# A change to a kernel

A Trainium2 kernel in Tile. Each change is traced through the code before it is run; then its result is given, and at the end why.

## The inputs

From the reference program:

~~~python
D_MODEL = 2048
BATCH = 1
SEQ = 256
DEPTH = 2
CHUNK = 64
Q_BLOCK = 128
EPS = 1e-6
N_BRANCH = 3
BRANCH_WIDTH = D_MODEL // 2
A_NOPE = 128
A_ROPE = 64
A_V = 128
A_HEADS = BRANCH_WIDTH // A_V
A_Q_RANK = D_MODEL // 4
A_KV_RANK = D_MODEL // 8
A_ROPE_THETA = 10000.0
B_DK = 64
B_DV = 128
B_HEADS = BRANCH_WIDTH // B_DV
B_ROT = B_DK // 4
B_ROPE_THETA = 500000.0
C_DH = 128
C_HEADS = BRANCH_WIDTH // C_DH
C_LEFT_CHUNKS = 8
C_BAND = (C_LEFT_CHUNKS + 1) * CHUNK
C_REL_MAX = 128
C_N_REL = (CHUNK - 1) + C_REL_MAX + 1
IN_SPLITS = (A_Q_RANK, A_KV_RANK, A_ROPE, BRANCH_WIDTH,
             B_HEADS * 2 * B_DK, B_HEADS * 2 * B_DK, B_HEADS * B_DV, BRANCH_WIDTH,
             C_HEADS * C_DH, C_HEADS * C_DH, C_HEADS * C_DH, BRANCH_WIDTH,
             N_BRANCH * D_MODEL)
D_IN = sum(IN_SPLITS)
SPLIT_POINTS = tuple(int(v) for v in np.cumsum(IN_SPLITS)[:-1])
kernel_name = "hybrid_mla_diff_chunkband_block"
_drawn_inputs = setup_inputs
def setup_inputs(seed: int = 0) -> dict:
    key = jax.random.key(seed)
    ks = jax.random.split(key, 18)
    def nrm(k, shape, scale):
        return jax.random.normal(k, shape, jnp.float32) * scale
    def gain(k, shape):
        return 1.0 + 0.02 * jax.random.normal(k, shape, jnp.float32)
    return {
        "x": nrm(ks[0], (BATCH, SEQ, D_MODEL), 1.0),
        "g_pre": gain(ks[1], (DEPTH, D_MODEL)),
        "w_in": nrm(ks[2], (DEPTH, D_MODEL, D_IN), D_MODEL ** -0.5),
        "a_g_cq": gain(ks[3], (DEPTH, A_Q_RANK)),
        "a_g_ckv": gain(ks[4], (DEPTH, A_KV_RANK)),
        "a_w_uq": nrm(ks[5], (DEPTH, A_Q_RANK, A_HEADS * (A_NOPE + A_ROPE)), A_Q_RANK ** -0.5),
        "a_w_ukv": nrm(ks[6], (DEPTH, A_KV_RANK, A_HEADS * (A_NOPE + A_V)), A_KV_RANK ** -0.5),
        "a_g_q": gain(ks[7], (DEPTH, A_NOPE + A_ROPE)),
        "a_g_k": gain(ks[8], (DEPTH, A_NOPE + A_ROPE)),
        "b_g_q": gain(ks[9], (DEPTH, B_DK)),
        "b_g_k": gain(ks[10], (DEPTH, B_DK)),
        "b_lam": nrm(ks[11], (DEPTH, 4, B_DK), 0.1),
        "b_g_sub": gain(ks[12], (DEPTH, B_DV)),
        "c_g_q": gain(ks[13], (DEPTH, C_DH)),
        "c_g_k": gain(ks[14], (DEPTH, C_DH)),
        "c_rel_bias": nrm(ks[15], (DEPTH, C_HEADS, C_N_REL), 0.2),
        "w_branch": nrm(ks[16], (DEPTH, N_BRANCH, BRANCH_WIDTH, D_MODEL), BRANCH_WIDTH ** -0.5),
        "w_out": nrm(ks[17], (DEPTH, D_MODEL, D_MODEL), D_MODEL ** -0.5),
    }
def setup_inputs(seed=0):
    import zlib
    import numpy as np
    out = dict(_drawn_inputs(seed))
    spreads = {}
    factors = {'g_pre': 3.761,
     'a_g_cq': 8.0,
     'a_g_ckv': 8.0,
     'a_g_q': 8.0,
     'a_g_k': 8.0,
     'b_g_q': 7.198,
     'b_g_k': 6.957,
     'b_g_sub': 8.0,
     'c_g_q': 8.0,
     'c_g_k': 8.0,
     'c_rel_bias': 4.613}
    for name, (base, spread) in spreads.items():
        noise = np.random.default_rng([zlib.crc32(name.encode()), seed]).standard_normal(out[name].shape)
        drawn = base * np.exp(spread * noise) if base else spread * noise
        out[name] = jnp.asarray(drawn.astype(out[name].dtype))
    for name, factor in factors.items():
        out[name] = (out[name] * factor).astype(out[name].dtype)
    return out
~~~

## The kernel

This version passes the check below. Parts that the changes do not touch are left out, as marked.

~~~python
import math
from contextlib import ExitStack
import concourse.bass as bass
import concourse.tile as tile
from concourse import mybir
from concourse._compat import with_exitstack
F32 = mybir.dt.float32
F32R = mybir.dt.float32r
AF = mybir.ActivationFunctionType
ALU = mybir.AluOpType
AX = mybir.AxisListType
P = 128
DEPTH = 2
SEQ = 256
DM = 2048
NT = SEQ // P
KT = DM // P
BW = 1024
HH = 4
EPS = 1e-6
BIG = 1e30
CHUNK = 64
A_SCALE = (128 + 64) ** -0.5
B_SCALE = 64 ** -0.5
C_SCALE = 128 ** -0.5
G_PRE, G_CQ, G_CKV = 0, 16, 20
G_AQ, G_AK, G_BQ, G_BK, G_BSUB, G_CQH, G_CKH = 22, 23, 24, 25, 26, 27, 28
NCOL = 29
T_AQC, T_AQS, T_AKC, T_AKS = 0, 64, 128, 192
T_BQC, T_BQS, T_BKC, T_BKS = 256, 272, 288, 304
NTAB = 320
NROW = NTAB + 256
NB = 383
def stream_plan():
    order = []
    for l in range(DEPTH):
        def win(name, lo, n):
            order.append(("w_in", l, lo, DM, n))
        win("cq", 0, 512)
        win("ckv", 512, 320)
        win("az", 832, 512)
        win("az", 832 + 512, 512)
        order.append(("uq", l, 0, 512, 512))
        order.append(("uq", l, 1024, 512, 512))
        order.append(("ukv", l, 0, 256, 512))
        order.append(("ukv", l, 1024, 256, 512))
        order.append(("uq", l, 512, 512, 512))
        order.append(("ukv", l, 512, 256, 512))
        order.append(("ukv", l, 1536, 256, 512))
        qb = 1856
        for hf in range(2):
            for s in (1, 0, 2, 3):
                win("b", qb + s * BW + hf * 512, 512)
        gb = 1856 + 8 * BW
        for j in range(4):
            win("g", gb + j * 512, 512)
            order.append(("br0", l, j * 512, BW, 512))
        qc = 1856 + 4 * BW
        for hf in range(2):
            for s in (1, 0, 3, 2):
                win("c", qc + s * BW + hf * 512, 512)
        for n in (1, 2):
            for j in range(4):
                win("g", gb + n * DM + j * 512, 512)
                order.append((f"br{n}", l, j * 512, BW, 512))
        for j in range(4):
# ... lines 67 to 69 left out
def trunk_kernel(ctx: ExitStack, tc: tile.TileContext, x, xT, w, cols, rows, tab, bias, ident_d, out):
    nc = tc.nc
    const = ctx.enter_context(tc.tile_pool(name="const", bufs=1))
    lay = ctx.enter_context(tc.tile_pool(name="lay", bufs=1))
    xgp = ctx.enter_context(tc.tile_pool(name="xgp", bufs=1))
    att = ctx.enter_context(tc.tile_pool(name="att", bufs=5))
    zp = ctx.enter_context(tc.tile_pool(name="zp", bufs=4))
    bigp = ctx.enter_context(tc.tile_pool(name="bigp", bufs=1))
    wrp = ctx.enter_context(tc.tile_pool(name="wrp", bufs=4))
    wsp = ctx.enter_context(tc.tile_pool(name="wsp", bufs=3))
    natp = ctx.enter_context(tc.tile_pool(name="natp", bufs=3))
    wk = ctx.enter_context(tc.tile_pool(name="wk", bufs=2))
    sm = ctx.enter_context(tc.tile_pool(name="sm", bufs=3))
    dram = ctx.enter_context(tc.tile_pool(name="dram", bufs=1, space=bass.MemoryType.DRAM))
    ps_m = ctx.enter_context(tc.tile_pool(name="ps_m", bufs=4, space=bass.MemoryType.PSUM))
    ps_s = ctx.enter_context(tc.tile_pool(name="ps_s", bufs=2, space=bass.MemoryType.PSUM))
    ps_t = ctx.enter_context(tc.tile_pool(name="ps_t", bufs=2, space=bass.MemoryType.PSUM))
    def att_tile(name, dt=F32R, shape=(P, 2, HH, SEQ)):
        return att.tile(list(shape), dt, tag="att", name=name)
    wfirst = wrp.tile([P, 2, 512], F32, tag="wr", name="l0cq_r0")
# ... lines 90 to 92 left out
    colt = const.tile([P, DEPTH, NCOL], F32, name="colt")
# ... lines 94 to 97 left out
    ones = const.tile([P, 2], F32, name="ones")
    nc.gpsimd.memset(ones, 1.0)
    nc.scalar.activation(ones[:, 1:2], ones[:, 0:1], AF.Copy)
    ident = const.tile([P, P], F32, name="ident")
    nc.gpsimd.dma_start(ident, ident_d)
    mhalf = const.tile([P, 16], F32, name="mhalf")
    nc.gpsimd.memset(mhalf, -0.5)
    maskt = const.tile([P, SEQ], F32, name="maskt")
    nc.gpsimd.memset(maskt, 0.0)
    nc.gpsimd.memset(maskt[0:CHUNK, P + CHUNK:], BIG)
    cgain = const.tile([P, DEPTH, 8], F32, name="cgain")
    warm = xgp.tile([P, 512], F32R, tag="xl3", name="warm")
    nc.vector.memset(warm.bitcast(F32), 0.0)
    wps = ps_t.tile([P, 512], F32, tag="t", name="wps")
    for i in range(12):
        nc.tensor.matmul(wps, warm[:, :P], warm, start=True, stop=True)
    state = {"off": 0, "n": 0}
    due = []
    away = set()
    def later(n, fn):
        due.append((state["n"] + n, fn))
    def run_due():
        state["n"] += 1
        for x in [x for x in due if x[0] <= state["n"]]:
            due.remove(x)
            x[1]()
    def matunit(lhs, K, N, name, pre=None):
        ps = [ps_m.tile([P, 512], F32, tag="mm", name=f"{name}_p{t}") for t in range(NT)]
        nk = K // P
        for c in range(nk // 2):
            if pre is not None:
                pre(c)
            o = state["off"]
            wr = wrp.tile([P, 2, 512], F32, tag="wr", name=f"{name}_r{c}") if o else wfirst
            state["off"] += 2 * P * N
            src = w[o:o + 2 * P * N].rearrange("(p k n) -> p k n", p=P, k=2)
            wh = wsp.tile([P, 2, 512], F32R, tag="wh", name=f"{name}_h{c}")
            wl = wsp.tile([P, 2, 512], F32R, tag="wl", name=f"{name}_l{c}")
            for ks in ((slice(0, 1), slice(1, 2)) if o == 0 else (slice(0, 2),)):
                if o:
                    state["last"] = nc.sync.dma_start(wr[:, ks, :N], src[:, ks, :])
                state["cast"] = nc.scalar.copy(wh[:, ks, :N], wr[:, ks, :N])
                nc.vector.tensor_tensor(out=wl[:, ks, :N], in0=wr[:, ks, :N], in1=wh[:, ks, :N].bitcast(F32),
                                        op=ALU.subtract)
            run_due()
            for k2 in range(2):
                kt = 2 * c + k2
                h, lo = lhs(kt)
                for t in range(NT):
                    ts = slice(t * P, (t + 1) * P)
                    first, last = kt == 0, kt == nk - 1
                    nc.tensor.matmul(ps[t][:, :N], h[:, ts], wh[:, k2, :N], start=first, stop=False)
                    nc.tensor.matmul(ps[t][:, :N], h[:, ts], wl[:, k2, :N], start=False, stop=False)
                    nc.tensor.matmul(ps[t][:, :N], lo[:, ts], wh[:, k2, :N], start=False, stop=last)
        return ps
    def split(dh, dl, src, gain=None):
        if gain is None:
            nc.scalar.copy(dh, src)
            nc.vector.tensor_tensor(out=dl, in0=src, in1=dh.bitcast(F32), op=ALU.subtract)
        else:
            nc.scalar.activation(dh, src, AF.Copy, scale=gain)
            nc.vector.scalar_tensor_tensor(out=dl, in0=src, scalar=gain, in1=dh.bitcast(F32),
                                           op0=ALU.mult, op1=ALU.subtract)
    def split_stacked(d0, d1, src, gain=None):
        a, b = slice(0, 64), slice(64, P)
        for hi, lo, d in ((a, b, d0), (b, a, d1)):
            if gain is None:
                nc.scalar.copy(d[hi], src[hi])
                nc.vector.tensor_tensor(out=d[lo], in0=src[hi], in1=d[hi].bitcast(F32), op=ALU.subtract)
            else:
                nc.scalar.activation(d[hi], src[hi], AF.Copy, scale=gain[hi])
                nc.vector.scalar_tensor_tensor(out=d[lo], in0=src[hi], scalar=gain[hi],
                                               in1=d[hi].bitcast(F32), op0=ALU.mult, op1=ALU.subtract)
    def split_twice(d0, d1, l0, l1, src):
        a, b = slice(0, 64), slice(64, P)
        for hi, lo, d, dl in ((a, b, d0, l0), (b, a, d1, l1)):
            for o in (hi, lo):
                nc.scalar.copy(d[o], src[hi])
                nc.vector.tensor_tensor(out=dl[o], in0=src[hi], in1=d[hi].bitcast(F32), op=ALU.subtract)
    def to_transposed(src, nblk, dh, dl, gain, name, per_block=False, put=None):
        for b0 in range(0, nblk, 2):
            pt = ps_t.tile([P, 2, SEQ], F32, tag="t", name=f"{name}_t{b0}")
            for b in range(2):
                for t in range(NT):
                    nc.tensor.transpose(out=pt[:, b, t * P:(t + 1) * P],
                                        in_=src(t)[:, (b0 + b) * P:(b0 + b + 1) * P], identity=ident)
            if put is not None:
                put(slice(b0, b0 + 2), pt)
            elif per_block:
                for b in range(2):
                    split(dh[:, b0 + b, :], dl[:, b0 + b, :], pt[:, b, :], gain(b0 + b))
            else:
                split(dh[:, b0:b0 + 2, :], dl[:, b0:b0 + 2, :], pt, gain)
    def nat_pair(name):
        return natp.tile([P, NT, 512], F32, tag="nat", name=name)
    def bounce(src, name, at, then=None, dst=None):
        turned = zp.tile([P, NT, 4, HH, 32], F32, tag="z", name=f"{name}_tu")
        scr = dram.tile([NT, P, 4, 128], F32, name=f"{name}_scr")
        for t in range(NT):
            nc.vector.transpose(turned[:, t].rearrange("p j b c -> p b j c"), src[:, t, :])
        dst = src if dst is None else dst
        flat = dst.rearrange("p t f -> p (t f)")
        away.add(name)
        def write():
            with tc.issue_after(state["last"].ins):
                nc.sync.dma_start(scr.rearrange("t p j f -> p t (j f)"), turned.rearrange("p t j b c -> p t (j b c)"))
        def read():
            sv = scr.rearrange("t (i r) j f -> j r (t i) f", r=32)
            with tc.issue_after(state["last"].ins):
                for j in range(4):
                    nc.sync.dma_start(flat[32 * j:32 * j + 32].rearrange("p (q f) -> p q f", f=128), sv[j])
            if then is None:
                away.remove(name)
        def use():
            with tc.issue_after(state["cast"].ins):
                then(flat)
            away.remove(name)
        later(at[0], write)
        later(at[1], read)
        if then is not None:
            later(at[2], use)
        return flat
    def bounced(z, b=None):
        v = z.rearrange("p (q b c) -> p q b c", b=HH, c=32)
        return v if b is None else v[:, :, b, :]
    def as_bounced(d):
        if len(d.shape) == 2:
            return d.rearrange("p (q c) -> p q c", c=32)
        return d.rearrange("p b (q c) -> p q b c", c=32)
    def from_bounced(z, dh, dl, gain, per_block=False, put=None):
        if per_block:
            for b in range(HH):
                split(as_bounced(dh[:, b, :]), as_bounced(dl[:, b, :]), bounced(z, b), gain(b))
            return
        if gain is not None:
            nc.scalar.activation(z, z, AF.Copy, scale=gain)
        if put is not None:
            put(bounced(z), as_bounced)
        else:
            split(as_bounced(dh), as_bounced(dl), bounced(z))
    def rstd(ss, n, width, name):
        nc.gpsimd.tensor_scalar(out=ss, in0=ss, scalar1=1.0 / width, scalar2=EPS, op0=ALU.mult, op1=ALU.add)
        nc.gpsimd.tensor_tensor(out=ss, in0=ss, in1=mhalf[:, :n], op=ALU.pow)
    def qk_natural(ps, gs, rcol, name):
        ng = 512 // gs
        pair = nat_pair(f"{name}_n")
        nats = [pair[:, t, :] for t in range(NT)]
        for t in range(NT):
            nc.scalar.copy(nats[t], ps[t])
        ss = sm.tile([P, NT, 8], F32, tag="ss", name=f"{name}_ss")
        for t in range(NT):
            sq = wk.tile([P, 512], F32, tag="sq", name=f"{name}_sq{t}")
            if rcol is None:
                nc.scalar.activation(sq, nats[t], AF.Square)
            else:
                nc.scalar.activation(sq, nats[t], AF.Square, scale=rcol[:, t:t + 1])
            nc.vector.tensor_reduce(out=ss[:, t, :ng], in_=sq.rearrange("p (g d) -> p g d", g=ng),
                                    axis=AX.X, op=ALU.add)
        for t in range(NT):
            rstd(ss[:, t, :ng], ng, gs, name)
            if rcol is not None:
                nc.gpsimd.tensor_tensor(out=ss[:, t, :ng], in0=ss[:, t, :ng],
                                        in1=rcol[:, t:t + 1].to_broadcast([P, ng]), op=ALU.mult)
            nc.vector.tensor_tensor(out=nats[t].rearrange("p (g d) -> p g d", g=ng),
                                    in0=nats[t].rearrange("p (g d) -> p g d", g=ng),
                                    in1=ss[:, t, :ng].unsqueeze(2).to_broadcast([P, ng, gs]), op=ALU.mult)
        return pair
    def rope(dst, src, ctab, stab, ng, half, eng, name):
        shp = [P, ng, 2 * half]
        hb = [P, ng, half]
        t1 = wk.tile([P, 512], F32, tag="sq", name=f"{name}_a")
        t2 = wk.tile([P, 512], F32, tag="sq", name=f"{name}_b")
        v1 = t1[:, :ng * 2 * half].rearrange("p (g d) -> p g d", g=ng)
        v2 = t2[:, :ng * 2 * half].rearrange("p (g d) -> p g d", g=ng)
        eng.tensor_tensor(out=v1, in0=src, in1=ctab.unsqueeze(1).to_broadcast(shp), op=ALU.mult)
        eng.tensor_tensor(out=v2[:, :, :half], in0=src[:, :, half:],
                          in1=stab[:, :half].unsqueeze(1).to_broadcast(hb), op=ALU.mult)
        eng.tensor_tensor(out=v2[:, :, half:], in0=src[:, :, :half],
                          in1=stab[:, half:].unsqueeze(1).to_broadcast(hb), op=ALU.mult)
        eng.tensor_tensor(out=dst, in0=v1, in1=v2, op=ALU.add)
    def vsplit(ps, rcol, name):
        v = att_tile(f"{name}_v", shape=(P, 2, NT, 512))
        for t in range(NT):
            split(v[:, 0, t, :], v[:, 1, t, :], ps[t], None if rcol is None else rcol[:, t:t + 1])
        return v
    def silu_gate(ps, rcol, name):
        z = zp.tile([P, NT, 512], F32, tag="z", name=name)
        for t in range(NT):
            nc.scalar.activation(z[:, t, :], ps[t], AF.Silu, scale=rcol[:, t:t + 1])
        return z
    def scores(parts, name):
        s = ps_s.tile([P, 512], F32, tag="s", name=name)
        for i, (a, b, both) in enumerate(parts):
            last = i == len(parts) - 1
            if both:
                nc.tensor.matmul(s[:, 0:SEQ].rearrange("p (m k) -> p m k", m=2), a[:, 0:P], b[:, :, 0:P],
                                 start=i == 0, stop=last)
            else:
                nc.tensor.matmul(s[:, 0:P], a[:, 0:P], b[:, 0, 0:P], start=i == 0, stop=last)
        todo = [(a, b[:, m, :]) for a, b, both in parts for m in range(1 + both)]
        for i, (a, b) in enumerate(todo):
            nc.tensor.matmul(s[:, SEQ:], a[:, P:SEQ], b, start=i == 0, stop=i == len(todo) - 1)
        return s
    def softmax_exp(s, add, mx, sums, name):
        p = wk.tile([P, 384], F32, tag="p", name=name, bufs=3)
        low = wk.tile([P, P], F32, tag="low", name=f"{name}_low")
        nc.vector.tensor_tensor(out=low, in0=s[:, P:SEQ], in1=add(0), op=ALU.add)
        for t in range(NT):
            so = s[:, 0:P] if t == 0 else s[:, SEQ:]
            o = slice(0, P) if t == 0 else slice(P, 384)
            nc.vector.tensor_tensor_reduce(out=so, in0=so, in1=low if t == 0 else add(t), scale=1.0, scalar=3e38,
                                           op0=ALU.add, op1=ALU.min, accum_out=mx[:, t:t + 1])
            nc.scalar.activation(p[:, o], so, AF.Exp, bias=mx[:, t:t + 1], scale=-1.0,
                                 accum_out=sums[:, t:t + 1])
        return p
    def p_transposed(p, name):
        pt = ps_t.tile([P, 512], F32, tag="t", name=f"{name}_pt")
        for b in range(3):
            nc.tensor.transpose(out=pt[:, b * P:(b + 1) * P], in_=p[:, b * P:(b + 1) * P], identity=ident)
        pp = wk.tile([P, 2, 384], F32R, tag="pp", name=f"{name}_pp")
        split(pp[:, 0, :], pp[:, 1, :], pt[:, :384])
        return pp
    def attend(p, v, hl, name):
        pp = p_transposed(p, name)
        o = ps_t.tile([P, NT, 2, P], F32, tag="t", name=f"{name}_o")
# ... lines 323 to 330 left out
        low = wk.tile([P, NT, P], F32, tag="olow", name=f"{name}_low")
# ... lines 332 to 334 left out
    def attend_transposed(p, v, hl, name):
        pp = p_transposed(p, name)
        o = ps_t.tile([P, 512], F32, tag="t", name=f"{name}_o")
# ... lines 338 to 345 left out
        low = wk.tile([P, NT, P], F32, tag="olow", name=f"{name}_low")
        nc.scalar.copy(low[:, 0, :], o[:, SEQ:384])
        nc.vector.tensor_tensor(out=o[:, P:SEQ], in0=o[:, P:SEQ], in1=low[:, 0, :], op=ALU.add)
        return o
    def mask_add(t):
        return maskt[:, P:] if t == 0 else maskt
    def simple_half(z, parts, v, add, name):
        zt = z
        assert f"{name}zT" not in away
        for hl in range(HH):
            n = f"{name}{hl}"
            mx = sm.tile([P, NT], F32, tag="mx", name=f"{n}_mx")
            su = sm.tile([P, NT], F32, tag="su", name=f"{n}_su")
            s = scores(parts(hl), f"{n}_s")
            p = softmax_exp(s, add(hl), mx, su, f"{n}_e")
            nc.vector.reciprocal(su, su)
            for t in range(NT):
                pc = p[:, 0:P] if t == 0 else p[:, P:384]
                nc.scalar.activation(pc, pc, AF.Copy, scale=su[:, t:t + 1])
            o = attend_transposed(p, v, hl, n)
            zc = bounced(zt, hl)
            nc.vector.tensor_tensor(out=zc, in0=as_bounced(o[:, :SEQ]), in1=zc, op=ALU.mult)
        return zt
    def diff_half(z, parts, v, nlam, name):
        for hl in range(HH):
            n = f"{name}{hl}"
            mx = sm.tile([P, 2, NT], F32, tag="mx2", name=f"{n}_mx")
            su = sm.tile([P, 2, NT], F32, tag="su2", name=f"{n}_su")
            rs = sm.tile([P, 2, NT], F32, tag="rs2", name=f"{n}_rs")
            cc = sm.tile([P, NT], F32, tag="cc", name=f"{n}_cc")
            ps = []
            for m in range(2):
                s = scores(parts(hl, m), f"{n}_s{m}")
                ps.append(softmax_exp(s, mask_add, mx[:, m, :], su[:, m, :], f"{n}_e{m}"))
            nc.vector.reciprocal(rs, su)
            nc.vector.scalar_tensor_tensor(out=cc, in0=su[:, 0, :], scalar=nlam, in1=rs[:, 1, :],
                                           op0=ALU.mult, op1=ALU.mult)
            p0, p1 = ps
            for t in range(NT):
                o = slice(0, P) if t == 0 else slice(P, 384)
                nc.vector.scalar_tensor_tensor(out=p0[:, o], in0=p1[:, o], scalar=cc[:, t:t + 1], in1=p0[:, o],
                                               op0=ALU.mult, op1=ALU.add)
            o = attend(p0, v, hl, n)
            ss = sm.tile([P, NT], F32, tag="ssb", name=f"{n}_ss")
            for t in range(NT):
                sq = wk.tile([P, 512], F32, tag="sq", name=f"{n}_sq{t}")
                nc.scalar.activation(sq[:, :P], o[:, t, :], AF.Square, scale=rs[:, 0, t:t + 1],
                                     accum_out=ss[:, t:t + 1])
            rstd(ss, NT, P, n)
            nc.gpsimd.tensor_tensor(out=ss, in0=ss, in1=rs[:, 0, :], op=ALU.mult)
            for t in range(NT):
                zc = z[:, t, hl * P:(hl + 1) * P]
                nc.vector.scalar_tensor_tensor(out=zc, in0=o[:, t, :], scalar=ss[:, t:t + 1], in1=zc,
                                               op0=ALU.mult, op1=ALU.mult)
    xg_next = None
    ssx = None
    x_src = x
    for l in range(DEPTH):
        lam_init = 0.8 - 0.6 * math.exp(-0.3 * l)
        def gcol(i, n=1):
            return colt[:, l, i:i + n]
        def xlhs(kt):
            return xgh[kt // 4][:, kt % 4, :], xgl[kt // 4][:, kt % 4, :]
        if l == 0:
            xgh = [xgp.tile([P, 4, SEQ], F32R, tag=f"xh{c}", name=f"xh0_{c}") for c in range(4)]
            xgl = [xgp.tile([P, 4, SEQ], F32R, tag=f"xl{c}", name=f"xl0_{c}") for c in range(4)]
        else:
            xgh, xgl = xg_next
        def first_split(c):
            if c:
                nc.sync.dma_start(xts[c // 2][:, 2 * (c % 2):2 * (c % 2) + 2, :], xT[:, 2 * c:2 * c + 2, :])
            for kt in (2 * c, 2 * c + 1):
                split(xgh[kt // 4][:, kt % 4, :], xgl[kt // 4][:, kt % 4, :], xts[kt // 4][:, kt % 4, :],
                      gcol(G_PRE + kt))
        def first_load():
            xn = bigp.tile([P, NT, 4, 512], F32, tag="big", name="xn")
            with tc.issue_after(state["last"].ins):
                nc.sync.dma_start(xn, x.rearrange("(t p) (j d) -> p t j d", p=P, j=4))
            return xn
        def first_norm(xn):
            ss = sm.tile([P, NT, 4], F32, tag="ssx", name="ssx0")
            with tc.issue_after(state["cast"].ins):
                for t in range(NT):
                    for j in range(4):
                        nc.scalar.activation(xn[:, t, j, :], xn[:, t, j, :], AF.Square,
                                             accum_out=ss[:, t, j:j + 1])
            return ss
        def norm_early(c):
            nonlocal ssx
            if c == 5:
                ssx = first_norm(xn)
        pcq = matunit(xlhs, DM, 512, f"l{l}cq", first_split if l == 0 else None)
        rcol = lay.tile([P, NT], F32, tag="rcol", name=f"rcol{l}")
# ... lines 439 to 443 left out
        rowt = wk.tile([P, 2, 512], F32, tag="g", name=f"rowt{l}").rearrange("p a b -> p (a b)")
        nc.sync.dma_start(rowt[:, :NROW], rows[l:l + 1, :].to_broadcast([P, NROW]))
        rt = lay.tile([P, NT, NTAB], F32, tag="rt", name=f"rt{l}")
        nc.sync.dma_start(rt, tab)
        nc.vector.tensor_tensor(out=rt, in0=rt, in1=rowt[:, :NTAB].unsqueeze(1).to_broadcast([P, NT, NTAB]),
                                op=ALU.mult)
        lam = lay.tile([P, 4], F32, tag="lam", name=f"lam{l}")
        lv = rowt[:, NTAB:NROW].rearrange("p (a b d) -> p a b d", a=2, b=2)
        lp = rowt[:, NROW:NROW + 128].rearrange("p (a d) -> p a d", a=2)
        nc.vector.tensor_tensor(out=lp, in0=lv[:, :, 0, :], in1=lv[:, :, 1, :], op=ALU.mult)
        nc.vector.tensor_reduce(out=lam[:, 0:2], in_=lp, axis=AX.X, op=ALU.add)
        nc.scalar.activation(lam[:, 0:2], lam[:, 0:2], AF.Exp)
        nc.vector.scalar_tensor_tensor(out=lam[:, 2:3], in0=lam[:, 1:2], scalar=-lam_init, in1=lam[:, 0:1],
                                       op0=ALU.add, op1=ALU.subtract)
        nlam = lam[:, 2:3]
        cg = cgain[:, l, :]
        for i, (g, s) in enumerate(((G_AQ, -A_SCALE), (G_BQ, -B_SCALE), (G_CQH, -C_SCALE),
                                    (G_BSUB, 1.0 - lam_init), (G_BK, 1.0))):
            nc.gpsimd.tensor_scalar(out=cg[:, i:i + 1], in0=gcol(g), scalar1=s, scalar2=0.0,
                                    op0=ALU.mult, op1=ALU.add)
        for i in (1, 4):
            for base in (0, 64):
                nc.gpsimd.memset(cg[base:base + 16, i:i + 1], 1.0)
        def in_unit(name, n=512):
            return matunit(xlhs, DM, n, f"l{l}{name}")
        ss = sm.tile([P, NT], F32, tag="sscq", name=f"sscq{l}")
        ncq = nat_pair(f"ncq{l}")
        for t in range(NT):
            sq = wk.tile([P, 512], F32, tag="sq", name=f"cq_sq{l}{t}")
            nc.scalar.activation(sq, pcq[t], AF.Square, scale=rcol[:, t:t + 1], accum_out=ss[:, t:t + 1])
            rstd(ss[:, t:t + 1], 1, 512, "cq")
            nc.gpsimd.tensor_tensor(out=ss[:, t:t + 1], in0=ss[:, t:t + 1], in1=rcol[:, t:t + 1], op=ALU.mult)
            nc.scalar.activation(ncq[:, t, :], pcq[t], AF.Copy, scale=ss[:, t:t + 1])
        abig = bigp.tile([P, 4, HH, SEQ], F32R, tag="big", name=f"abig{l}")
        cqh, cql = abig[:, 0], abig[:, 1]
        bounce(ncq, f"cqT{l}", (9, 11, 14),
               lambda z: from_bounced(z, cqh, cql, lambda b: gcol(G_CQ + b), per_block=True))
        if l:
            pkv = in_unit("ckv", 320)
        ss = sm.tile([P, NT, 2], F32, tag="sskv", name=f"sskv{l}")
        kvpair = nat_pair(f"nkv{l}")
        nkv = [kvpair[:, t, :] for t in range(NT)]
        for t in range(NT):
            sq = wk.tile([P, 512], F32, tag="sq", name=f"kv_sq{l}{t}")
            nc.scalar.activation(sq[:, :256], pkv[t][:, :256], AF.Square, scale=rcol[:, t:t + 1],
                                 accum_out=ss[:, t, 0:1])
            nc.scalar.activation(sq[:, 256:320], pkv[t][:, 256:320], AF.Square, scale=rcol[:, t:t + 1],
                                 accum_out=ss[:, t, 1:2])
            rstd(ss[:, t, 0:1], 1, 256, "kv")
            rstd(ss[:, t, 1:2], 1, 64, "kr")
            nc.gpsimd.tensor_tensor(out=ss[:, t, :], in0=ss[:, t, :], in1=rcol[:, t:t + 1].to_broadcast([P, 2]),
                                    op=ALU.mult)
            nat = nkv[t]
            nc.scalar.activation(nat[:, :256], pkv[t][:, :256], AF.Copy, scale=ss[:, t, 0:1])
            nc.scalar.activation(nat[:, 256:320], pkv[t][:, 256:320], AF.Copy, scale=ss[:, t, 1:2])
            kr0 = nat[:, 256:320].unsqueeze(1)
            rope(nat[:, 320:384].unsqueeze(1), kr0, rt[:, t, T_AKC:T_AKC + 64], rt[:, t, T_AKS:T_AKS + 64],
                 1, 32, nc.gpsimd, f"kr{l}{t}")
            nc.gpsimd.tensor_copy(nat[:, 256:320], nat[:, 320:384])
        kv = wk.tile([P, 4, SEQ], F32R, tag="g", name=f"ckv{l}")
        krt = lay.tile([P, 2, SEQ], F32R, tag="krt", name=f"krt{l}")
        to_transposed(lambda t: nkv[t], 2, kv[:, 0:2, :], kv[:, 2:4, :], lambda b: gcol(G_CKV + b), f"kvT{l}",
                      per_block=True)
        pt = ps_t.tile([P, 2, SEQ], F32, tag="t", name=f"krT{l}")
        for t in range(NT):
            nc.tensor.transpose(out=pt[:, 0, t * P:(t + 1) * P], in_=nkv[t][:, 256:384], identity=ident)
        split(krt[:, 0, :], krt[:, 1, :], pt[:, 0, :])
        def cqlhs(kt):
            return cqh[:, kt, :], cql[:, kt, :]
        def kvlhs(kt):
            return kv[:, kt, :], kv[:, 2 + kt, :]
        bh = [None, None]
        bl = [None, None]
        def b_split(z, hf, name, gain=None):
            bh[hf] = zp.tile([P, HH, SEQ], F32R, tag=f"bh{hf}", name=f"{name}h", bufs=1)
            bl[hf] = zp.tile([P, HH, SEQ], F32R, tag=f"bl{hf}", name=f"{name}l", bufs=1)
            assert not [x for x in away if x.startswith(name)]
            from_bounced(z, bh[hf], bl[hf], gain)
        za = [None, None]
        qr = [None, None]
        for hf in range(2):
            n = f"l{l}a{hf}"
            za[hf] = bounce(silu_gate(in_unit(f"az{hf}"), rcol, f"{n}z"), f"{n}zT", (7, 9))
        for hf in range(2):
            n = f"l{l}a{hf}"
            assert f"cqT{l}" not in away
            nat = qk_natural(matunit(cqlhs, 512, 512, f"{n}uq"), 128, None, f"{n}q")
            qt = att_tile(f"{n}q")
            qh, ql = qt[:, 0], qt[:, 1]
            to_transposed(lambda t: nat[:, t, :], HH, qh, ql, cg[:, 0:1], f"{n}qT")
            if hf == 0:
                natr = qk_natural(matunit(cqlhs, 512, 512, f"{n}ur"), 64, None, f"{n}r")
                for t in range(NT):
                    v = natr[:, t, :].rearrange("p (g d) -> p g d", g=8)
                    rope(v, v, rt[:, t, T_AQC:T_AQC + 64], rt[:, t, T_AQS:T_AQS + 64], 8, 32, nc.vector,
                         f"{n}rr{t}")
                for h2 in range(2):
                    q2 = qr[h2] = abig[:, 2 + h2]
                    to_transposed(lambda t: natr[:, t, h2 * 256:(h2 + 1) * 256], 2, None, None, None,
                                  f"{n}rT{h2}",
                                  put=lambda bs, pt: split_stacked(q2[:, 0:2, :], q2[:, 2:4, :], pt))
            natk = qk_natural(matunit(kvlhs, 256, 512, f"{n}uk"), 128, None, f"{n}k")
            kt2 = att_tile(f"{n}k")
            to_transposed(lambda t: natk[:, t, :], HH, kt2[:, 0], kt2[:, 1], gcol(G_AK), f"{n}kT")
            v = vsplit(matunit(kvlhs, 256, 512, f"{n}uv"), None, f"{n}v")
            def parts(hl):
                qs = qr[hf][:, (hl % 2) * 2 + hl // 2, :]
                return [(qh[:, hl, :], kt2[:, :, hl, :], True), (qs, krt, True), (ql[:, hl, :], kt2[:, :, hl, :], False)]
            za[hf] = simple_half(za[hf], parts, v, lambda hl: mask_add, n)
        for hf in range(2):
            b_split(za[hf], hf, f"l{l}a{hf}")
        zb = [None, None]
        for hf in range(2):
            n = f"l{l}b{hf}"
            op = {}
            for i, nm in ((1, "k"), (0, "q")):
                nat = qk_natural(in_unit(f"b{hf}{nm}"), 64, rcol, f"{n}{nm}")
                c0 = T_BQC if i == 0 else T_BKC
                for t in range(NT):
                    v = nat[:, t, :].rearrange("p (g d) -> p g d", g=8)[:, :, :16]
                    rope(v, v, rt[:, t, c0:c0 + 16], rt[:, t, c0 + 16:c0 + 32], 8, 8, nc.gpsimd, f"{n}{nm}r{t}")
                if nm == "k":
                    d = [att_tile(f"{n}{nm}{m}") for m in range(2)]
                    put = lambda pt, v, d=d: split_twice(v(d[0][:, 0]), v(d[1][:, 0]), v(d[0][:, 1]), v(d[1][:, 1]), pt)
                else:
                    d = att_tile(f"{n}{nm}")
                    d = [d[:, 0], d[:, 1]]
                    put = lambda pt, v, d=d: split_stacked(v(d[0]), v(d[1]), pt)
                bounce(nat, f"{n}{nm}T", (11, 13, 15),
                       lambda z, i=i, put=put: from_bounced(z, None, None, cg[:, 1:2] if i == 0 else cg[:, 4:5], put=put))
                op[nm] = d
            v = vsplit(in_unit(f"b{hf}v"), rcol, f"{n}v")
            zb[hf] = silu_gate(in_unit(f"b{hf}z"), rcol, f"{n}z")
            def bparts(hl, m):
                return [(op["q"][m][:, hl, :], op["k"][m][:, :, hl, :], True)]
            assert not {f"{n}kT", f"{n}qT"} & away
            diff_half(zb[hf], bparts, v, nlam, n)
            zb[hf] = bounce(zb[hf], f"{n}bT", (20, 22))
        yacc = bigp.tile([P, NT, DM], F32, tag="big", name=f"yacc{l}")
        yh = [None] * 4
        yl = [None] * 4
        def gate_branch(n):
            for j in range(4):
                nm = f"l{l}n{n}j{j}"
                js = slice(j * 512, (j + 1) * 512)
                pg = in_unit(f"g{n}{j}")
                g = wk.tile([P, NT, 512], F32, tag="g", name=f"{nm}g")
                for t in range(NT):
                    nc.scalar.activation(g[:, t, :], pg[t], AF.Sigmoid, scale=rcol[:, t:t + 1])
                pb = matunit(lambda kt: (bh[kt // 4][:, kt % 4, :], bl[kt // 4][:, kt % 4, :]), BW, 512, f"{nm}b")
                for t in range(NT):
                    dst = yacc[:, t, js] if n == 0 else g[:, t, :]
                    nc.vector.tensor_tensor(out=dst, in0=pb[t], in1=g[:, t, :], op=ALU.mult)
                    if n > 0:
                        nc.vector.tensor_tensor(out=yacc[:, t, js], in0=yacc[:, t, js], in1=g[:, t, :],
                                                op=ALU.add)
                if n == 2:
                    yt = att_tile(f"{nm}y")
                    yh[j], yl[j] = yt[:, 0], yt[:, 1]
                    if j < 3:
                        yz = zp.tile([P, NT, 512], F32, tag="z", name=f"{nm}yz")
                        bounce(yacc[:, :, js], f"{nm}yT", (9, 11, 13),
                               lambda z, yt=yt: from_bounced(z, yt[:, 0], yt[:, 1], None), yz)
                    else:
                        to_transposed(lambda t: yacc[:, t, js], 4, yh[j], yl[j], None, f"{nm}yT")
        gate_branch(0)
        for hf in range(2):
            b_split(zb[hf], hf, f"l{l}b{hf}", cg[:, 3:4])
        zc = [None, None]
        for hf in range(2):
            n = f"l{l}c{hf}"
            bt = wk.tile([P, HH, SEQ], F32, tag="g", name=f"{n}bias")
            for h in range(HH):
                nc.gpsimd.dma_start(bt[:, h, :], bass.AP(
                    tensor=bias.tensor, offset=bias.offset + (l * 8 + hf * HH + h) * NB, ap=[[1, P], [1, SEQ]]))
            nc.scalar.activation(bt, bt, AF.Copy, scale=-1.0)
            nc.gpsimd.memset(bt[0:CHUNK, :, 0:CHUNK], BIG)
            op = {}
            for i, nm in ((1, "k"), (0, "q")):
                nat = qk_natural(in_unit(f"c{hf}{nm}"), 128, rcol, f"{n}{nm}")
                th = op[nm] = att_tile(f"{n}{nm}")
                bounce(nat, f"{n}{nm}T", (8, 10, 12), lambda z, th=th, i=i: from_bounced(
                    z, th[:, 0], th[:, 1], cg[:, 2:3] if i == 0 else gcol(G_CKH)))
            zc[hf] = bounce(silu_gate(in_unit(f"c{hf}z"), rcol, f"{n}z"), f"{n}zT", (6, 8))
            v = vsplit(in_unit(f"c{hf}v"), rcol, f"{n}v")
            assert not {f"{n}kT", f"{n}qT"} & away
            def cparts(hl):
                q, k = op["q"], op["k"][:, :, hl, :]
                return [(q[:, 0, hl, :], k, True), (q[:, 1, hl, :], k, False)]
            def cadd(hl):
                return lambda t: bt[:, hl, P - 1::-1] if t == 0 else bt[:, hl, ::-1]
            zc[hf] = simple_half(zc[hf], cparts, v, cadd, n)
        gate_branch(1)
        for hf in range(2):
            b_split(zc[hf], hf, f"l{l}c{hf}")
        gate_branch(2)
        xres = bigp.tile([P, NT, DM], F32, tag="big", name=f"xres{l}")
        nc.gpsimd.dma_start(xres, x_src.rearrange("(t p) d -> p t d", p=P))
        more = l + 1 < DEPTH
        if more:
            xscr = dram.tile([SEQ, DM], F32, name=f"xscr{l}")
            ssx = sm.tile([P, NT, 4], F32, tag="ssx", name=f"ssx{l + 1}")
            xg_next = ([None] * 4, [None] * 4)
        dstv = (xscr if more else out).rearrange("(t p) d -> p t d", p=P)
        for j in range(4):
            js = slice(j * 512, (j + 1) * 512)
            po = matunit(lambda kt: (yh[kt // 4][:, kt % 4, :], yl[kt // 4][:, kt % 4, :]), DM, 512, f"l{l}o{j}")
            for t in range(NT):
                nc.vector.tensor_tensor(out=xres[:, t, js], in0=po[t], in1=xres[:, t, js], op=ALU.add)
                if more:
                    sq = wk.tile([P, 512], F32, tag="sq", name=f"x_sq{l + 1}{t}{j}")
                    nc.scalar.activation(sq, xres[:, t, js], AF.Square, accum_out=ssx[:, t, j:j + 1])
                if not more:
                    nc.sync.dma_start(dstv[:, t, js], xres[:, t, js])
            if more:
                nc.gpsimd.dma_start(dstv[:, :, js], xres[:, :, js])
            if more:
                xg_next[0][j] = xgp.tile([P, 4, SEQ], F32R, tag=f"xh{j}", name=f"xh{l + 1}_{j}")
                xg_next[1][j] = xgp.tile([P, 4, SEQ], F32R, tag=f"xl{j}", name=f"xl{l + 1}_{j}")
                def gx(b, j=j, l=l):
                    return colt[:, l + 1, G_PRE + 4 * j + b:G_PRE + 4 * j + b + 1]
                if j < 3:
                    bounce(xres[:, :, js], f"x{l + 1}T{j}", (7, 9, 11),
                           lambda z, j=j, gx=gx: from_bounced(z, xg_next[0][j], xg_next[1][j], gx, per_block=True),
                           nat_pair(f"x{l + 1}n{j}"))
                else:
                    to_transposed(lambda t: xres[:, t, js], 4, xg_next[0][j], xg_next[1][j], gx, f"x{l + 1}T{j}",
                                  per_block=True)
        if more:
            x_src = xscr
    assert not due and not away
def _pack(inputs):
    import numpy as np
# ... lines 677 to 688 left out
    o = 0
    for name, l, lo, k, n in plan:
        blk = src[name][l, :, lo:lo + n].reshape(k // 256, 2, P, n).transpose(0, 2, 1, 3)
        w[o:o + k * n].reshape(k // 256, P, 2, n)[...] = blk
        o += k * n
# ... lines 694 to 696 left out
    for l in range(DEPTH):
        cols[:, l, G_PRE:G_PRE + 16] = a["g_pre"][l].reshape(16, P).T
        cols[:, l, G_CQ:G_CQ + 4] = a["a_g_cq"][l].reshape(4, P).T
        cols[:, l, G_CKV:G_CKV + 2] = a["a_g_ckv"][l].reshape(2, P).T
        cols[:, l, G_AQ] = a["a_g_q"][l, :128]
# ... lines 702 to 707 left out
        parts = []
# ... lines 709 to 712 left out
    def rope_const(dim, theta, s):
        e = np.arange(0, dim, 2, dtype=np.float32) / np.float32(dim)
        inv = np.float32(1) / (np.float64(theta) ** e.astype(np.float64)).astype(np.float32)
        ang = np.arange(SEQ, dtype=np.float32)[:, None] * inv[None, :]
        c, sn = np.cos(ang), np.sin(ang)
        return [(np.concatenate([c, c], -1) * s).astype(f), (np.concatenate([-sn, sn], -1) * s).astype(f)]
# ... lines 719 to 725 left out
def kernel(**inputs):
# ... lines 727 to 731 left out
    args = [nc.dram_tensor(k, v.shape, mybir.dt.from_np(v.dtype), kind="ExternalInput").ap()
            for k, v in arrays.items()]
    args.append(nc.dram_tensor("out", (SEQ, DM), F32, kind="ExternalOutput").ap())
# ... lines 735 to 739 left out
~~~

## The check

Each version is built for the chip and then run in the instruction-level simulator with its race detector on. The run must end, and the outputs must be finite and agree with the reference within bounds. A version can fail by a data race, a semaphore race, a deadlock, NaN or inf, wrong values, a read of memory that it has not written, or a refusal by the build. The simulator fills memory that was never written with NaN and refuses most reads of bytes that still belong to an earlier tile. Tile gives a tile its slot at its first write; tiles of one tag take their slots in the order in which the code first writes them, while other ready work may be reordered; a deadlock over slots is found when the kernel is built.

## Change 1, to the kernel above

~~~diff
--- before.py
+++ after.py
@@ -39,11 +39,11 @@
         win("cq", 0, 512)
         win("ckv", 512, 320)
         win("az", 832, 512)
-        win("az", 832 + 512, 512)
         order.append(("uq", l, 0, 512, 512))
         order.append(("uq", l, 1024, 512, 512))
         order.append(("ukv", l, 0, 256, 512))
         order.append(("ukv", l, 1024, 256, 512))
+        win("az", 832 + 512, 512)
         order.append(("uq", l, 512, 512, 512))
         order.append(("ukv", l, 512, 256, 512))
         order.append(("ukv", l, 1536, 256, 512))
@@ -208,33 +208,40 @@
                     nc.sync.dma_start(flat[32 * j:32 * j + 32].rearrange("p (q f) -> p q f", f=128), sv[j])
             if then is None:
                 away.remove(name)
-        def use():
+        def use(b0):
             with tc.issue_after(state["cast"].ins):
-                then(flat)
-            away.remove(name)
+                then(flat, slice(b0, b0 + 2))
+            if b0:
+                away.remove(name)
         later(at[0], write)
         later(at[1], read)
         if then is not None:
-            later(at[2], use)
+            later(at[2], lambda: use(0))
+            later(at[2] + 1, lambda: use(2))
         return flat
-    def bounced(z, b=None):
-        v = z.rearrange("p (q b c) -> p q b c", b=HH, c=32)
-        return v if b is None else v[:, :, b, :]
+    def bounced(z, b):
+        return z.rearrange("p (q b c) -> p q b c", b=HH, c=32)[:, :, b, :]
     def as_bounced(d):
         if len(d.shape) == 2:
             return d.rearrange("p (q c) -> p q c", c=32)
         return d.rearrange("p b (q c) -> p q b c", c=32)
-    def from_bounced(z, dh, dl, gain, per_block=False, put=None):
-        if per_block:
-            for b in range(HH):
-                split(as_bounced(dh[:, b, :]), as_bounced(dl[:, b, :]), bounced(z, b), gain(b))
-            return
-        if gain is not None:
-            nc.scalar.activation(z, z, AF.Copy, scale=gain)
+    def from_bounced(z, bs, dh, dl, gain, put=None):
         if put is not None:
-            put(bounced(z), as_bounced)
+            nc.scalar.activation(bounced(z, bs), bounced(z, bs), AF.Copy, scale=gain)
+            put(bounced(z, bs), lambda d: as_bounced(d[:, bs, :]))
+        elif gain is None:
+            split(as_bounced(dh[:, bs, :]), as_bounced(dl[:, bs, :]), bounced(z, bs))
         else:
-            split(as_bounced(dh), as_bounced(dl), bounced(z))
+            one = not callable(gain)
+            if one:
+                nc.scalar.activation(as_bounced(dh[:, bs, :]), bounced(z, bs), AF.Copy, scale=gain)
+            for b in range(bs.start, bs.stop):
+                g = gain if one else gain(b)
+                h, lo, zb = as_bounced(dh[:, b, :]), as_bounced(dl[:, b, :]), bounced(z, b)
+                if not one:
+                    nc.scalar.activation(h, zb, AF.Copy, scale=g)
+                nc.vector.scalar_tensor_tensor(out=lo, in0=zb, scalar=g, in1=h.bitcast(F32),
+                                               op0=ALU.mult, op1=ALU.subtract)
     def rstd(ss, n, width, name):
         nc.gpsimd.tensor_scalar(out=ss, in0=ss, scalar1=1.0 / width, scalar2=EPS, op0=ALU.mult, op1=ALU.add)
         nc.gpsimd.tensor_tensor(out=ss, in0=ss, in1=mhalf[:, :n], op=ALU.pow)
@@ -280,10 +287,13 @@
         for t in range(NT):
             split(v[:, 0, t, :], v[:, 1, t, :], ps[t], None if rcol is None else rcol[:, t:t + 1])
         return v
+    def gates(z, ps, rcol, func):
+        i = nc.scalar.activation(z[:, 1, :], ps[1], func, scale=rcol[:, 1:2])
+        with tc.issue_after(i.ins):
+            nc.scalar.activation(z[:, 0, :], ps[0], func, scale=rcol[:, 0:1])
     def silu_gate(ps, rcol, name):
         z = zp.tile([P, NT, 512], F32, tag="z", name=name)
-        for t in range(NT):
-            nc.scalar.activation(z[:, t, :], ps[t], AF.Silu, scale=rcol[:, t:t + 1])
+        gates(z, ps, rcol, AF.Silu)
         return z
     def scores(parts, name):
         s = ps_s.tile([P, 512], F32, tag="s", name=name)
@@ -476,8 +486,8 @@
             nc.scalar.activation(ncq[:, t, :], pcq[t], AF.Copy, scale=ss[:, t:t + 1])
         abig = bigp.tile([P, 4, HH, SEQ], F32R, tag="big", name=f"abig{l}")
         cqh, cql = abig[:, 0], abig[:, 1]
-        bounce(ncq, f"cqT{l}", (9, 11, 14),
-               lambda z: from_bounced(z, cqh, cql, lambda b: gcol(G_CQ + b), per_block=True))
+        bounce(ncq, f"cqT{l}", (9, 11, 14) if l else (4, 6, 7),
+               lambda z, bs: from_bounced(z, bs, cqh, cql, lambda b: gcol(G_CQ + b)))
         if l:
             pkv = in_unit("ckv", 320)
         ss = sm.tile([P, NT, 2], F32, tag="sskv", name=f"sskv{l}")
@@ -518,14 +528,14 @@
             bh[hf] = zp.tile([P, HH, SEQ], F32R, tag=f"bh{hf}", name=f"{name}h", bufs=1)
             bl[hf] = zp.tile([P, HH, SEQ], F32R, tag=f"bl{hf}", name=f"{name}l", bufs=1)
             assert not [x for x in away if x.startswith(name)]
-            from_bounced(z, bh[hf], bl[hf], gain)
+            for b0 in (0, 2):
+                from_bounced(z, slice(b0, b0 + 2), bh[hf], bl[hf], gain)
         za = [None, None]
         qr = [None, None]
         for hf in range(2):
             n = f"l{l}a{hf}"
-            za[hf] = bounce(silu_gate(in_unit(f"az{hf}"), rcol, f"{n}z"), f"{n}zT", (7, 9))
-        for hf in range(2):
-            n = f"l{l}a{hf}"
+            za[hf] = bounce(silu_gate(in_unit(f"az{hf}"), rcol, f"{n}z"), f"{n}zT", (6, 8))
+            az_end = state["n"]
             assert f"cqT{l}" not in away
             nat = qk_natural(matunit(cqlhs, 512, 512, f"{n}uq"), 128, None, f"{n}q")
             qt = att_tile(f"{n}q")
@@ -546,12 +556,12 @@
             kt2 = att_tile(f"{n}k")
             to_transposed(lambda t: natk[:, t, :], HH, kt2[:, 0], kt2[:, 1], gcol(G_AK), f"{n}kT")
             v = vsplit(matunit(kvlhs, 256, 512, f"{n}uv"), None, f"{n}v")
-            def parts(hl):
+            def parts(hl, hf=hf, qh=qh, ql=ql, kt2=kt2):
                 qs = qr[hf][:, (hl % 2) * 2 + hl // 2, :]
                 return [(qh[:, hl, :], kt2[:, :, hl, :], True), (qs, krt, True), (ql[:, hl, :], kt2[:, :, hl, :], False)]
-            za[hf] = simple_half(za[hf], parts, v, lambda hl: mask_add, n)
-        for hf in range(2):
-            b_split(za[hf], hf, f"l{l}a{hf}")
+            def attention(hf=hf, parts=parts, v=v, n=n):
+                b_split(simple_half(za[hf], parts, v, lambda hl: mask_add, n), hf, n)
+            later(az_end + 10 - state["n"], attention)
         zb = [None, None]
         for hf in range(2):
             n = f"l{l}b{hf}"
@@ -569,8 +579,9 @@
                     d = att_tile(f"{n}{nm}")
                     d = [d[:, 0], d[:, 1]]
                     put = lambda pt, v, d=d: split_stacked(v(d[0]), v(d[1]), pt)
-                bounce(nat, f"{n}{nm}T", (11, 13, 15),
-                       lambda z, i=i, put=put: from_bounced(z, None, None, cg[:, 1:2] if i == 0 else cg[:, 4:5], put=put))
+                at = (11, 13, 15) if hf == 0 else (16, 18, 20) if nm == "k" else (12, 14, 15)
+                bounce(nat, f"{n}{nm}T", at, lambda z, bs, i=i, put=put: from_bounced(
+                    z, bs, None, None, cg[:, 1:2] if i == 0 else cg[:, 4:5], put=put))
                 op[nm] = d
             v = vsplit(in_unit(f"b{hf}v"), rcol, f"{n}v")
             zb[hf] = silu_gate(in_unit(f"b{hf}z"), rcol, f"{n}z")
@@ -578,7 +589,7 @@
                 return [(op["q"][m][:, hl, :], op["k"][m][:, :, hl, :], True)]
             assert not {f"{n}kT", f"{n}qT"} & away
             diff_half(zb[hf], bparts, v, nlam, n)
-            zb[hf] = bounce(zb[hf], f"{n}bT", (20, 22))
+            zb[hf] = bounce(zb[hf], f"{n}bT", (28, 30))
         yacc = bigp.tile([P, NT, DM], F32, tag="big", name=f"yacc{l}")
         yh = [None] * 4
         yl = [None] * 4
@@ -588,8 +599,7 @@
                 js = slice(j * 512, (j + 1) * 512)
                 pg = in_unit(f"g{n}{j}")
                 g = wk.tile([P, NT, 512], F32, tag="g", name=f"{nm}g")
-                for t in range(NT):
-                    nc.scalar.activation(g[:, t, :], pg[t], AF.Sigmoid, scale=rcol[:, t:t + 1])
+                gates(g, pg, rcol, AF.Sigmoid)
                 pb = matunit(lambda kt: (bh[kt // 4][:, kt % 4, :], bl[kt // 4][:, kt % 4, :]), BW, 512, f"{nm}b")
                 for t in range(NT):
                     dst = yacc[:, t, js] if n == 0 else g[:, t, :]
@@ -603,7 +613,7 @@
                     if j < 3:
                         yz = zp.tile([P, NT, 512], F32, tag="z", name=f"{nm}yz")
                         bounce(yacc[:, :, js], f"{nm}yT", (9, 11, 13),
-                               lambda z, yt=yt: from_bounced(z, yt[:, 0], yt[:, 1], None), yz)
+                               lambda z, bs, yt=yt: from_bounced(z, bs, yt[:, 0], yt[:, 1], None), yz)
                     else:
                         to_transposed(lambda t: yacc[:, t, js], 4, yh[j], yl[j], None, f"{nm}yT")
         gate_branch(0)
@@ -622,8 +632,8 @@
             for i, nm in ((1, "k"), (0, "q")):
                 nat = qk_natural(in_unit(f"c{hf}{nm}"), 128, rcol, f"{n}{nm}")
                 th = op[nm] = att_tile(f"{n}{nm}")
-                bounce(nat, f"{n}{nm}T", (8, 10, 12), lambda z, th=th, i=i: from_bounced(
-                    z, th[:, 0], th[:, 1], cg[:, 2:3] if i == 0 else gcol(G_CKH)))
+                bounce(nat, f"{n}{nm}T", (8, 10, 12), lambda z, bs, th=th, i=i: from_bounced(
+                    z, bs, th[:, 0], th[:, 1], cg[:, 2:3] if i == 0 else gcol(G_CKH)))
             zc[hf] = bounce(silu_gate(in_unit(f"c{hf}z"), rcol, f"{n}z"), f"{n}zT", (6, 8))
             v = vsplit(in_unit(f"c{hf}v"), rcol, f"{n}v")
             assert not {f"{n}kT", f"{n}qT"} & away
@@ -664,7 +674,7 @@
                     return colt[:, l + 1, G_PRE + 4 * j + b:G_PRE + 4 * j + b + 1]
                 if j < 3:
                     bounce(xres[:, :, js], f"x{l + 1}T{j}", (7, 9, 11),
-                           lambda z, j=j, gx=gx: from_bounced(z, xg_next[0][j], xg_next[1][j], gx, per_block=True),
+                           lambda z, bs, j=j, gx=gx: from_bounced(z, bs, xg_next[0][j], xg_next[1][j], gx),
                            nat_pair(f"x{l + 1}n{j}"))
                 else:
                     to_transposed(lambda t: xres[:, t, js], 4, xg_next[0][j], xg_next[1][j], gx, f"x{l + 1}T{j}",
~~~

### Trace

1. Hunks in order.
 - `stream_plan`: `az` second half moves after `ukv` 1024.
 - `bounce.use`: runs twice, for heads 0:2 and 2:4, at `at[2]` and `at[2]+1`.
 - `bounced`/`from_bounced`: take a head slice. With a gain, hi comes from ACT and lo from VectorE `scalar_tensor_tensor`.
 - `gates`: t=1 is read first, then t=0 behind `issue_after`. Touches tags `z`, `g`, `mm`.
 - `cqT` timing is (4, 6, 7) at layer 0.
 - `b_split`: two slices.
 - A branch: one loop, with attention deferred by `later`. Touches `att`, `z`, `bh*`, `bl*`.
 - B bounces: new timings, and `bT` goes to (28, 30).
 - y, c and x lambdas: new argument `bs`.

2. Weight stream. Consumption for A is now az0, uq 0, ur (uq 1024), uk0 (ukv 0), uv0 (ukv 1024), az1, uq 512, uk1 (ukv 512), uv1 (ukv 1536). The printed plan gives exactly that order. `matunit` advances by `2*P*N` per chunk, the same size as each packed chunk. B and C orders are unchanged. Part of `stream_plan` is left out, but no hunk touches that part.

3. Does cq arrive before `uq`? At layer 0 `pkv` is already computed, as `if l:` skips it here, so the bounce is registered just before az0. Az0 makes 8 `run_due` calls: write at 4, read at 6, `use(0)` at 7, `use(2)` at 8. `assert f"cqT{l}" not in away` follows the eighth. At layer 1, ckv and az0 give 16 calls and the uses are at 14 and 15. The first write of `abig` (tag `big`, 1 slot) at layer 0 comes during az0, while the printed readers of `xn` are in `first_norm` at chunk 5 of an earlier unit. The wiring of `norm_early` is left out. Closed on the printed lines.

4. Deferred attention, hf=0. Call the az0 end n0. The units uq 2, ur 2, uk 1, uv 1 give n0+6, so `later(az_end + 10 - state["n"], attention)` is `later(4)`, the fourth chunk of az1. The z read is at n0+8, so `assert f"{name}zT" not in away` holds. hf=1: n1=n0+14; uq, uk and uv take 4 calls; attention comes at n1+10, chunk 6 of the b0k unit, after the read at n1+8.

5. Late binding: does attention 0 see values of hf=1? `parts(hl, hf=hf, qh=qh, ql=ql, kt2=kt2)` binds its tiles, and `attention(hf=hf, parts=parts, v=v, n=n)` binds the rest. `qr` and `za` are lists per layer. `krt` and `abig` are not rebound before n1+10. `v` is rebound by the rope loops, but the default took the `vsplit` tile. The `put` and `then` lambdas bind `put`, `i`, `th`, `yt` and `gx`; `cg`, `cqh` and `gcol` are read late, within their own layer. `run_due` iterates over a snapshot and attention registers nothing. Closed.

6. Attention inside an open `matunit`. The unit holds two `mm` tiles with an accumulation open. Attention uses `s` and `t` tiles, which are other banks: the pools total 4+2+2=8, and two live tiles never share a bank. The Trainium skill (PSUM) puts `first_mm` clearing at the one bank holding the output, so the open sums keep their bits. `sq` and `mx` have no half-finished user there, since `qk_natural` completes between units.

7. `att`, 5 slots. First writes: a0q, a0k, a0v; attention 0 is emitted in az1, before a1q, a1k and a1v. With six A tiles, a1v takes a slot whose readers are already emitted. Count from n2 at the start of B. Attention 1 is at 6. b0k ends at 8, with uses at 23 and 24; v is at 24; q ends at 16, with uses at 31 and 32; z ends at 32. Four B tiles k0, k1, v, q follow a1's three, whose last readers come at 6. For hf=1: k ends at 40, uses 60 and 61; q ends at 48, uses 63 and 64; v is split at 56; z ends at 64. `diff_half` of b0 is emitted at 32, so k0 at 60 finds released slots. The assertion on `kT`, `qT` holds at 32 and 64, because `use(2)` runs in the last chunk. Closed.

8. `z`, 4 slots, with the late `bT`. At n2+48 live: zb0, its `turned` (until write 32+28=60), b1k `turned` (until 40+16=56), b1q `turned` (until 48+12=60). That is exactly four. The next first write is the zb1 gate at 64, after all three writes are emitted. Then zb0, zb1 and zb1's `turned` remain. Its write at 92 and read at 94 fall within `gate_branch(0)`, which ends at 64+48=112, before `b_split`. In A, az0's z is last read at n0+10, before the az1 gate. No fifth live tile was found.

9. `nat`, 3 slots. ncq and nkv live, uq natural third, with ncq done at n0. In B, b1k lives 32..61 region and b1q to 64; only two are held. Correction: b1k's tile is first written at 40, after its unit; the count of two stands. The next nat is c0k, after gate 0.

10. Half uses elsewhere. C: k uses 20 and 21, q uses 28 and 29, z read at 32 in the last chunk of v, and attention follows. y2 is bounced at 36 with uses 49 and 50; `o0` reads kt 8 at its fifth chunk, 53. x2 is bounced at 24 with uses 35 and 36; layer 1 `cq` starts after 32 and reads kt 8 at 37, one chunk after the second half is emitted. `run_due` precedes the matmuls of a chunk, so it holds. y3 is written at 48 before y2 at 49: four y tiles fit.

11. Shapes and halves. `bounced(z, slice)` is [P,8,2,32]; `as_bounced(d[:, bs, :])` turns [P,2,256] into [P,8,2,32]. With int b both are [P,8,32]. Two slices cover heads 0..3 once. With a gain, hi is round(gain·z) and lo is gain·z minus hi, from unscaled z, so gain applies once. With `put`, z is scaled in place per slice, and the slices are disjoint. Operands are SBUF and start in the same quadrant as before; F32R results are read through `bitcast(F32)`. `callable` is false for an access pattern and true for the lambdas. `split_twice` receives `v(d[0][:, 0])` as [P,4,256] sliced on heads: legal.

12. `gates`. `i.ins` is the same form as `state["cast"].ins`. ps[0]'s last matmul precedes ps[1]'s, so the ACT order t=1 then t=0 waits for nothing that needs t=0 first. Both halves of z and g are written before the transposes or multiplies. `issue_after` adds one same-engine edge, from an earlier instruction to a later one, so no cycle.

13. A slot or queue cycle? Could the read DMA at 6 sit behind weight loads that wait for casts behind `use(0)`? Every edge added points from emitted-earlier to emitted-later instructions, and slot waits above are all on readers emitted earlier. Emission order is therefore itself a valid schedule. DRAM `scr` has its own name per bounce; even before, zb0's write at 52 fell between b1k's write at 51 and read at 53, so one shared slot would already have been held twice. Closed.

14. Weighing. No fault was found. The riskiest new access is attention 0 inside az1 reading bounced `za[0]`, closed by the read at n0+8 against attention at n0+10. Next is the `z` count of four at n2+48, closed by the writes at 56 and 60 before 64. The forecast is a pass, with residual risk in the tight slots and the omitted lines.

Verdict before the run: it passes the check (chance of passing: 87 in 100).

### Result

The version passed the check. It also gave the right result on a Trainium2 chip.

## Why change 1 passed

A near version read memory that it had not written, or went out of bounds:

~~~text
RuntimeError: Attempt to read data for sbuf tensor abig0_520 (id: 81) accessed memory that's potentially conflicting with
  - xn_327 (line 431, id: 48)
~~~

From that version to this one:

~~~diff
--- before.py
+++ after.py
@@ -487,5 +487,5 @@
         abig = bigp.tile([P, 4, HH, SEQ], F32R, tag="big", name=f"abig{l}")
         cqh, cql = abig[:, 0], abig[:, 1]
-        bounce(ncq, f"cqT{l}", (9, 11, 14),
+        bounce(ncq, f"cqT{l}", (9, 11, 14) if l else (4, 6, 7),
                lambda z, bs: from_bounced(z, bs, cqh, cql, lambda b: gcol(G_CQ + b)))
         if l:
@@ -537,5 +537,5 @@
             za[hf] = bounce(silu_gate(in_unit(f"az{hf}"), rcol, f"{n}z"), f"{n}zT", (6, 8))
             az_end = state["n"]
-            assert hf == 0 or f"cqT{l}" not in away
+            assert f"cqT{l}" not in away
             nat = qk_natural(matunit(cqlhs, 512, 512, f"{n}uq"), 128, None, f"{n}q")
             qt = att_tile(f"{n}q")
~~~

Merging the two `for hf` loops of the A branch into one, with the second `az` unit moved in `stream_plan` to match, puts only az0, eight chunks, between the layer 0 `cqT` bounce and the first `matunit(cqlhs, 512, 512, f"{n}uq")`. The bounce must therefore finish within eight `run_due` calls. `(9, 11, 14) if l else (4, 6, 7)` does this: write at 4, read at 6, `use(0)` at 7 and `use(2)` at 8, and `use(2)` removes the name before `assert f"cqT{l}" not in away`. At layer 1 ckv and az0 give sixteen chunks, and the uses at 14 and 15 fit.

The near version used (9, 11, 14) at both layers, and `hf == 0 or` switched the assertion off for the first half. At layer 0 the DRAM write then came at chunk 9, uq's first, and the uses at 14 and 15. The uq matmuls at 9 and 10 and the ur matmuls at 11 and 12 read `cqh` and `cql` before any split had written them. `abig` shares the one-slot tag `big` with `xn`, so the message names a read of `abig0_520` against `xn_327`. The reading instruction is not named; uq's first matmuls are likely.

The rule comes from the check and the message: most reads of bytes that still belong to an earlier tile are refused, the one here among them. Emission order in the code decides it.

The trace in hindsight. Step 3 decided it: "write at 4, read at 6, `use(0)` at 7, `use(2)` at 8", before the first cq read. The near run confirms that this place fails with later timings. Step 14 ranked `za[0]` as riskiest instead; that also holds, with the read at n0+8 and attention at n0+10.

Step 9's "32..61" was corrected there to a first write at 40.

Step 3's order of `xn` readers before `abig` rested on left-out lines that call `norm_early`. The pass settles, for the simulator, that doubt, and, for the build, that the `z` tiles fit their four slots and the absence of a slot deadlock. The chip run separately gave the right result.

To carry over. When a change reorders units around work deferred by a chunk count, recount for each layer the chunks between registration and first read, and keep the assertion on that read unconditional.
